# A change to a kernel

A Trainium2 kernel in raw Bass. Each change is traced through the code before it is run; then its result is given, and at the end why.

## The inputs

From the reference program:

~~~python
D_MODEL = 1024
BATCH = 1
SEQ = 1024
DEPTH = 1
GLA_HEADS = 4
GLA_DK = 64
GLA_DV = 128
GLA_RANK = 16
GLA_GATE_TEMP = 16.0
GLA_CHUNK = 64
GLA_WIDTH = GLA_HEADS * GLA_DV
DIFF_HEADS = 4
DIFF_DH = 64
DIFF_DV = 2 * DIFF_DH
DIFF_WIDTH = DIFF_HEADS * DIFF_DV
Q_BLOCK = 128
MIX_WIDTH = GLA_WIDTH + DIFF_WIDTH
REL_BUCKETS = 32
REL_MAX_DIST = 128
D_FF = 2816
CONV_WIDTH = 3
N_MOD = 6
EPS = 1e-6
IN_SIZES = (
    GLA_HEADS * GLA_DK,
    GLA_HEADS * GLA_DK,
    GLA_WIDTH,
    GLA_WIDTH,
    GLA_RANK,
    GLA_RANK,
    DIFF_HEADS * 2 * DIFF_DH,
    DIFF_HEADS * 2 * DIFF_DH,
    DIFF_WIDTH,
)
IN_TOTAL = sum(IN_SIZES)
_first_inputs = first_inputs
_narrow_inputs = first_inputs
DEPTH_2 = 2
GRID_W = 64
CTX_LEN = 256
MIX_WIDTH_2 = D_MODEL
S5_WIDTH = (3 * MIX_WIDTH_2) // 4
FNET_WIDTH = MIX_WIDTH_2 - S5_WIDTH
S5_H = 16
S5_GROUPS = S5_WIDTH // S5_H
S5_P = 64
FNET_GROUPS = 4
FNET_GW = FNET_WIDTH // FNET_GROUPS
POOL_WIDTH = MIX_WIDTH_2 // 2
CONV_K = 3
def setup_inputs(seed=0):
    out = dict(first_inputs(seed))
    for name, value in second_inputs(seed + 1).items():
        if name != "x":
            out[name + "_2"] = value
    return out
def setup_inputs(seed=0):
    import zlib
    import numpy as np
    out = dict(_drawn_inputs(seed))
    spreads = {}
    factors = {'diff_lambda_q1': 30.656,
     'diff_lambda_q2': 8.0,
     'ctx_2': 64.0,
     'c_ctx_2': 64.0,
     'norm_g_2': 8.0,
     'ada_b_2': 3.869,
     's5_lam_re_2': 64.0,
     's5_lam_im_2': 37.728,
     's5_log_step_2': 58.92,
     's5_b_re_2': 49.072,
     's5_b_im_2': 43.24,
     's5_c_re_2': 53.624,
     's5_c_im_2': 50.536,
     's5_d_2': 7.824,
     's5_glu_w_2': 2.905,
     's5_glu_b_2': 42.532,
     'pool_scale_2': 41.186,
     'final_g_2': 8.005}
    for name, (base, spread) in spreads.items():
        noise = np.random.default_rng([zlib.crc32(name.encode()), seed]).standard_normal(out[name].shape)
        drawn = base * np.exp(spread * noise) if base else spread * noise
        out[name] = __import__('jax').numpy.asarray(drawn.astype(out[name].dtype))
    for name, factor in factors.items():
        out[name] = (out[name] * factor).astype(out[name].dtype)
    return out
~~~

## The kernel

This version passes the check below. Parts that the changes do not touch are left out, as marked.

~~~python
import numpy as np
import concourse.bass as bass
from concourse import mybir
from contextlib import ExitStack
F32 = mybir.dt.float32
F32R = mybir.dt.float32r
ACT = mybir.ActivationFunctionType
ALU = mybir.AluOpType
P = 128
D = 1024
L = 1024
KD = D // P
LC = 256
LS = LC + L
BANK = 512
EPS = 1e-6
HEADS = 4
DK = 64
CHUNK = 64
NCHUNK = L // CHUNK
TT = L // P
# ... lines 22 to 24 left out
LINE = 2 * L
# ... lines 26 to 29 left out
GROUPS = 48
SH = 16
SP_ = 64
CT = 8
# ... lines 34 to 36 left out
GB = 6
MB = 3
SLOTS = CT + 2
# ... lines 40 to 46 left out
VEC = {}
_at = 0
for _name, _n in VEC_SIZES:
    VEC[_name] = _at
# ... lines 51 to 54 left out
CONST = {}
_at = 0
for _name, _n in CONST_SIZES:
    CONST[_name] = _at
# ... lines 59 to 63 left out
def in_pairs(engine, n, body, after_first=lambda: None):
# ... lines 65 to 88 left out
        self.hi_ready = ctx.enter_context(nc.semaphore("w_hi_ready"))
        self.split = ctx.enter_context(nc.semaphore("w_split"))
# ... lines 91 to 97 left out
        self.taken = 0
def project(nc, st, name, weights, n, kb, rhs_hi, rhs_lo, tokens, evacuator, evacuate, store=None, before=(), beside=None, stats=None,
            after=None, ahead=(), tail=None, late=False, early=0, vector_low=False, warm=0, open_gate=None, following=None):
    base, loads, taken, ready = st.strips, tuple(st.loads), st.taken, st.ready
# ... lines 102 to 107 left out
    with ExitStack() as ctx:
        ps = [ctx.enter_context(nc.psum_tensor(f"ps_{name}{s}", [P, banks * BANK], F32)) if s == 0 or (stats is None and open_gate is None) else
              (stats.last_ps if stats is not None else open_gate.room)
              for s in range(2)]
# ... lines 112 to 115 left out
        def _(sp):
# ... lines 117 to 130 left out
            def put(i):
                if store.back is not None and i:
                    take_back(i - 1)
                sp.wait_ge(st.evacuated, taken + i + 1)
# ... lines 135 to 160 left out
        def _(act):
# ... lines 162 to 173 left out
            def settle(i):
                if evacuator == "scalar":
                    take_out(act, i)
                if stats is not None:
                    act.wait_ge(st.evacuated, taken + i + 1)
# ... lines 179 to 219 left out
        def _(dve):
# ... lines 221 to 240 left out
            for i in range(n):
# ... lines 242 to 255 left out
                if after is not None:
                    dve.wait_ge(st.evacuated, taken + i + 1)
# ... lines 258 to 261 left out
        def _(pe):
# ... lines 263 to 286 left out
            for i in range(2, n):
                pe.wait_ge(st.split, base + i + 1)
                pe.wait_ge(st.evacuated, taken + i - 1)
# ... lines 290 to 318 left out
class StripPairs:
# ... lines 320 to 323 left out
    KH = KD // 2
    def __init__(self, nc, st, ctx, name, n, inputs, places):
        self.nc, self.st, self.n, self.inputs, self.places = nc, st, n, inputs, places
        self.sums = [ctx.enter_context(nc.sbuf_tensor(f"{name}_sum{s}", [P, BANK], F32))[:, :] for s in range(3)]
        self.kept, self.u2, self.u3 = (ctx.enter_context(nc.sbuf_tensor(f"{name}_{t}", [P, BANK], F32))[:, :] for t in ("kept", "u2", "u3"))
# ... lines 329 to 341 left out
        at = (self.PRODUCTS * q + m - (2 if self.closing(q, m) else 0)) % 4
# ... lines 343 to 417 left out
class PairInputs:
    KH = KD // 2
# ... lines 420 to 431 left out
    def first(self, dve):
        v, half, of = self.nc.vector, self.KH, self.norm.scaled_half
        t1, t2, t3 = (t[2] for t in (self.t1, self.t2, self.t3))
        v.tensor_tensor(self.rise[:, :], self.norm.shift[:, half:KD], self.norm.shift[:, 0:half], ALU.subtract).then_inc(self.formed, 1)
        v.tensor_tensor(t1, of(1, 0), of(0, 0), ALU.subtract).then_inc(self.formed, 1)
# ... lines 437 to 443 left out
    def fourth(self, dve):
        half, of = self.KH, self.norm.scaled_half
# ... lines 446 to 449 left out
    def high(self, act, which):
# ... lines 451 to 454 left out
        of = self.norm.scaled_half(0, self.KH) if which == 3 else to[2]
        self.nc.scalar.copy(to[0], of).then_inc(self.high_ready, 1)
    def low_of(self, dve, which):
        to, at = {2: (self.t2, 1), 3: (self.t3, 3), 1: (self.t1, 2), 4: (self.t4, 4)}[which]
# ... lines 459 to 462 left out
        of = self.norm.scaled_half(0, self.KH) if which == 4 else to[2]
        self.nc.vector.tensor_tensor(low, of, high.bitcast(F32), ALU.subtract).then_inc(self.low_ready, 1)
# ... lines 465 to 467 left out
def odd_mixer(nc, g, st, x, rhs_hi, rhs_lo, y, work, before, inputs, ahead, open_gate, spilled):
    S = 4
# ... lines 470 to 473 left out
    n, N = len(ALONE), len(PAIRS)
    FIRST_B, FIRST_Z = S, S + 2
    units = [g.dram[w][j] for w, j in ALONE] + list(ahead)
    base, loads, taken = st.strips, tuple(st.loads), st.taken
    room = work[:, 0:S, :].rearrange("p a t -> p (a t)")
    pad, win = room[:, 0:PADDED], [room[:, (1 + s) * PADDED:(2 + s) * PADDED] for s in range(2)]
    at = -(-3 * PADDED // 64) * 64
# ... lines 481 to 483 left out
    taps = lambda k, j: g.vecs[:, VEC["conv_w2"] + 4 * k + j:VEC["conv_w2"] + 4 * k + j + 1]
    halves = (slice(0, BANK), slice(BANK, L))
    with ExitStack() as ctx:
        ps = [ctx.enter_context(nc.psum_tensor("ps_odd0", [P, L], F32)), open_gate.room, before.rms.last_ps, before.rms.ps]
# ... lines 488 to 518 left out
        def _(sp):
# ... lines 520 to 522 left out
            for a, b in ((0, 0), (8, L - 8)):
                sp.dma_start(edges[:, :, a:a + 8], g.dram["pool_inv"][:, b:b + 8].unsqueeze(0).to_broadcast([P, S, 8])).then_inc(loaded, 16)
# ... lines 525 to 527 left out
            sp.wait_ge(st.evacuated, taken)
# ... lines 529 to 544 left out
        def _(act):
# ... lines 546 to 560 left out
            def take_pool(s):
                act.wait_ge(multiplied, s + 1)
                at = VEC["pool_scale"] + s
                nc.scalar.mul(y[:, s, :], ps_pool[:, :], g.vecs[:, at:at + 1]).then_inc(pool_taken, 1)
            def silu(q, s):
                here = out(q)[s]
                if s == 0:
                    act.wait_ge(pairs.added, 5 * q + 5)
                nc.scalar.activation(here, here, ACT.Silu).then_inc(activated, 1)
            def pad_strip(s):
                act.wait_ge(st.evacuated, taken + s + 1)
# ... lines 572 to 581 left out
            def middle_tap(j):
# ... lines 583 to 589 left out
                nc.scalar.mul(conv[j], y[:, S + j, :], taps(1, j)).then_inc(tapped, 1)
# ... lines 591 to 667 left out
        def _(pe):
# ... lines 669 to 689 left out
            for q in range(N):
                for m in range(StripPairs.PRODUCTS):
                    if q == 0:
                        inputs.wait(pe, m)
                        if m == 0:
                            pe.wait_ge(st.evacuated, taken + 1)
                        if m == 4:
                            pe.wait_ge(st.evacuated, taken + 2)
# ... lines 698 to 706 left out
            pe.wait_ge(st.evacuated, taken + S)
            keep_warm(nc, st.g, ps[3][:, 0:2 * P], 4)
        @block.vector
        def _(dve):
# ... lines 711 to 742 left out
            def gate(k, of):
# ... lines 744 to 746 left out
                nc.vector.tensor_tensor(y[:, k, :], y[:, k, :], of, ALU.mult).then_inc(gated, 1)
            def path(q, h):
                to, of = y[:, S + q, halves[h]], pairs.u2 if h else pairs.u3
                if h == 0:
                    dve.wait_ge(pairs.copied, 2 * q + 2)
                nc.vector.tensor_tensor(to, to, of, ALU.mult).then_inc(pathed, 1)
# ... lines 753 to 894 left out
        self.ps = psum
# ... lines 896 to 913 left out
        for ready, at, a in ((self.nm.half_out, self.half0 + 1, 0), (out[0], out[1], BANK)):
# ... lines 915 to 929 left out
    def mean(self, dve, ps=None):
# ... lines 931 to 943 left out
        for ready, at, x, tiles, first, stop in (
                (self.nm.added, self.added0 + k, self.acc, range(self.tiles), True, False),
                (self.nm.half_squared, self.half0 + 1, self.sq[k % 2], range(self.tiles // 2), False, False),
                (self.nm.squared, self.strips0 + k + 1, self.sq[k % 2], range(self.tiles // 2, self.tiles), False, True)):
# ... lines 948 to 981 left out
        self.nc, self.g, self.nm, self.x, self.ps, self.sq, self.acc = nc, g, nm, x, psum, squares, acc
# ... lines 983 to 1008 left out
        at = self.HALVES[h]
# ... lines 1010 to 1013 left out
        at = self.HALVES[h]
# ... lines 1015 to 1020 left out
        at = h * BANK + h * self.TILES
# ... lines 1022 to 1046 left out
class SplitHalves(Part):
# ... lines 1048 to 1058 left out
        self.strips, self.taken, self.loaded = st.strips, st.taken, st.loads[1]
# ... lines 1060 to 1077 left out
        at = self.rms.HALVES[h]
# ... lines 1079 to 1086 left out
        at = self.rms.HALVES[h]
# ... lines 1088 to 1110 left out
    def scalar(self, act):
# ... lines 1112 to 1115 left out
        act.wait_ge(st.evacuated, self.taken)
# ... lines 1117 to 1154 left out
        at = (1 - h) * KD + k
# ... lines 1156 to 1289 left out
        self.nc, self.st, self.k, self.ps, self.function, self.bias, self.out, self.other = nc, st, k, ps, function, bias, out, other
# ... lines 1291 to 1297 left out
        self.nc.scalar.activation(self.ps, self.ps, self.function, bias=self.bias).then_inc(self.activated, 1)
# ... lines 1299 to 1304 left out
        self.nc, self.k, self.out, self.both = nc, k, out, z
# ... lines 1306 to 1314 left out
    def __init__(self, x, dram, loaded, scalar_reads=False, behind=None):
        self.behind = behind
        self.x, self.dram, self.loaded, self.scalar_reads = x, dram, loaded, scalar_reads
# ... lines 1318 to 1350 left out
NPAR = sum(a * b for _, (a, b) in PAR_SIZES)
def par_views(par):
    views, at = {}, 0
# ... lines 1354 to 1357 left out
class S5Parameters:
# ... lines 1359 to 1364 left out
        def tile(name, cols, dt=F32):
            return ctx.enter_context(nc.sbuf_tensor(name, [P, cols], dt))[:, :]
        self.nc, self.g, self.f, self.par = nc, g, f, par
# ... lines 1368 to 1456 left out
    def raise_powers(self, dve):
# ... lines 1458 to 1460 left out
        for doubling, m in enumerate((1, 2, 4)):
            re, im = self.power(m)
            shape = [P, m, GROUPS]
# ... lines 1464 to 1496 left out
    def place_powers(self, pool):
# ... lines 1498 to 1504 left out
        for rows, ahead in ((lower, True), (upper, False)):
# ... lines 1506 to 1508 left out
            for c, name in enumerate(("pw_b_re", "pw_b_im")):
                here = out[name][rows, :, ::-1] if ahead else out[name][rows, :, :]
# ... lines 1511 to 1513 left out
    def place_inputs(self, pool, half):
# ... lines 1515 to 1517 left out
        tmp = self.wide_tmp.rearrange("p (g h) -> p g h", h=SH)
# ... lines 1519 to 1522 left out
        at = 3 + 3 * half
        pool.wait_ge(by_pool, at)
        v.tensor_tensor(out[to], x, wide(self.f_re), ALU.mult).then_inc(by_pool, 1)
        v.tensor_tensor(tmp, y, wide(self.f_im), ALU.mult).then_inc(by_pool, 1)
        pool.wait_ge(by_pool, at + 2)
        v.tensor_tensor(out[to], out[to], tmp, op).then_inc(by_pool, 1)
def front(nc, g, st, nm, lam, x_in, mixed, cond):
    PIECES = 4
    HALF = KD // 2 * BANK
    with ExitStack() as ctx:
# ... lines 1533 to 1543 left out
        row = [ctx.enter_context(nc.sbuf_tensor(f"ada_row{s}", [P, BANK], F32)) for s in range(PIECES)]
        select = ctx.enter_context(nc.sbuf_tensor("ada_select", [P, 3], F32))
        ps = [ctx.enter_context(nc.psum_tensor(f"ps_ada{s}", [P, BANK], F32)) for s in range(PIECES)]
# ... lines 1547 to 1555 left out
        def _(sp):
            sp.dma_start(g.vecs[:, :], g.dram["vecs"]).then_inc(consts_loaded, 16)
            sp.dma_start(g.consts[:, :], g.dram["consts"]).then_inc(consts_loaded, 16)
# ... lines 1559 to 1569 left out
        def _(act):
# ... lines 1571 to 1585 left out
            for i in range(PIECES):
                act.wait_ge(half_done, 2 * i + 2)
                nc.scalar.copy(row[i][:, :], ps[i][:, :]).then_inc(row_ready, 1)
# ... lines 1589 to 1621 left out
        def _(dve):
# ... lines 1623 to 1625 left out
            for j in range(4):
                at = CONST["ident"] + 32 * j
                nc.vector.tensor_copy(select[32 * j:32 * j + 32, :], g.consts[32 * j:32 * j + 32, at:at + 3]).then_inc(selected, 1)
# ... lines 1629 to 1639 left out
def projections(nc, g, st, x_in, qk, fwd, mixed, kst_tok, decay, norm, hi, lo, cond, image_stored):
# ... lines 1641 to 1647 left out
    PIECES = 8
# ... lines 1649 to 1661 left out
    with ExitStack() as ctx:
        dec_w = ctx.enter_context(nc.sbuf_tensor("dec_w", [64, 2 * P], F32))
        ps = [ctx.enter_context(nc.psum_tensor(f"ps_in{s}", [P, L], F32)) for s in range(2)]
# ... lines 1665 to 1689 left out
        ident = g.consts[:, CONST["ident"]:CONST["ident"] + P]
# ... lines 1691 to 1723 left out
        def _(act):
# ... lines 1725 to 1731 left out
            def first_half(r, s, d):
# ... lines 1733 to 1736 left out
                nc.scalar.activation(z, ps_z, ACT.Identity, bias=g.vecs[:, at:at + 1]).then_inc(z_placed, 1)
# ... lines 1738 to 1838 left out
        def _(dve):
            def weigh(p):
                if p >= 2:
                    dve.wait_ge(summed, p - 1)
                for k in range(KD):
                    h = 2 * p + k // 4
                    here = w[h % 4][:, (k % 4) * BANK:(k % 4 + 1) * BANK]
# ... lines 1846 to 1848 left out
                    if k == 0:
                        nc.vector.tensor_scalar(acc[p % 2], here, by, None, ALU.mult).then_inc(weighted, 1)
                    else:
                        dve.wait_ge(weighted, KD * p + k)
                        nc.vector.scalar_tensor_tensor(acc[p % 2], here, by, acc[p % 2], ALU.mult, ALU.add).then_inc(weighted, 1)
            def modulate():
                at = 4 * FIRST
                dve.wait_ge(summed, PIECES)
                nc.vector.tensor_tensor(g.mod[:, at:at + 4 * PIECES, 0], ps_mod,
                                        g.vecs[:, VEC["b_ada"] + at:VEC["b_ada"] + at + 4 * PIECES], ALU.add).then_inc(modulated, 1)
# ... lines 1859 to 1925 left out
def gla_mixer(nc, g, mixed, kd, vtok, qk, fwd, kst_tok, decay, states):
# ... lines 1927 to 1930 left out
    with ExitStack() as ctx:
# ... lines 1932 to 1962 left out
        ident = g.consts[:, CONST["ident"]:CONST["ident"] + P]
        masks = g.consts[:, CONST["mask_fwd"]:CONST["mask_fwd"] + 2 * P].unsqueeze(1).to_broadcast([P, 2, 2 * P])
        block = ctx.enter_context(nc.Block())
        def gated_qk(d, s, h):
            row, by_dir = slice(DK * h, DK * h + DK), qk if d else fwd
            return by_dir[row, s, :], by_dir[row, 2 + s, :]
# ... lines 1969 to 2001 left out
        def _(pool):
            for h in range(HEADS):
                pool.wait_ge(silu_ready, h + 1)
                nc.gpsimd.tensor_scalar(mixed[:, h, :], mixed[:, h, :], g.vecs[:, VEC["gla_norm"] + h:VEC["gla_norm"] + h + 1],
                                        None, ALU.mult).then_inc(gate_ready, 1)
        @block.tensor
        def _(pe):
            def update(u):
# ... lines 2010 to 2012 left out
                for n in range(HALF * half, HALF * half + HALF):
                    tile, row, at = n // 2, CHUNK * (n % 2), (n // 2 % 4) * P
                    for h in range(2):
                        last = nc.tensor.matmul(ps_update[u][DK * h:DK * h + DK, n % 2, at:at + P],
                                                kst_tok[c][row:row + CHUNK, tile * P + DK * h:tile * P + DK * h + DK],
                                                vtok[row:row + CHUNK, tile, 2 * (c % 2) + h, :], start=True, stop=True)
# ... lines 2019 to 2029 left out
            def outputs(n):
# ... lines 2031 to 2041 left out
                for d in range(2):
                    for c in range(2):
                        for h in range(2):
                            row, tok = slice(DK * h, DK * h + DK), t * P + c * CHUNK
                            last = nc.tensor.matmul(o[c * CHUNK:(c + 1) * CHUNK, h, at:at + P], gated_qk(d, s, h)[0][:, tok:tok + CHUNK],
                                                    states[row, 2 * d + s, 2 * t + c, :], start=False, stop=(d == 1))
                last.then_inc(done, 1)
            def turn(b):
                pe.wait_ge(scaled, b + 1)
                for j in range(2):
                    for h in range(2):
                        last = nc.tensor.transpose(ps_o[b % 2][:, h, j * P:(j + 1) * P], o_n[b % 2][:, h, j, :], ident)
# ... lines 2054 to 2071 left out
        def _(dve):
# ... lines 2073 to 2097 left out
            def scale(b):
# ... lines 2099 to 2103 left out
                by = rs[:, 4 * b:4 * b + 4].rearrange("p (h j) -> p h j", h=2).unsqueeze(3).to_broadcast([P, 2, 2, P])
                nc.vector.tensor_tensor(o_n[b % 2][:, :, :, :], slots(b).rearrange("p h (j v) -> p h j v", j=2), by,
                                        ALU.mult).then_inc(scaled, 1)
            def gate(b):
                s, at = 2 * b // TT, (2 * b % TT) * P
                here = mixed[:, 2 * s:2 * s + 2, at:at + 2 * P]
# ... lines 2110 to 2112 left out
                nc.vector.tensor_tensor(here, slots(b), here, ALU.mult).then_inc(gated, 1)
# ... lines 2114 to 2134 left out
class BiasLine:
# ... lines 2136 to 2145 left out
    def tensor(self, pe, ps):
        pe.wait_ge(self.loaded, 32)
        for i, a in enumerate(range(0, LINE, BANK)):
            last = self.nc.tensor.matmul(ps[32 * i:32 * i + HEADS, 0:BANK], self.table[:, :], self.onehot[:, a:a + BANK], start=True, stop=True)
        last.then_inc(self.looked_up, 1)
    def scalar(self, act, ps):
        act.wait_ge(self.looked_up, 1)
        for i, a in enumerate(range(0, LINE, BANK)):
# ... lines 2154 to 2157 left out
def bias_image(g, engine, image_stored, piece):
    t, h = piece // HEADS, piece % HEADS
    rows = bass.AP(tensor=g.dram["line"].tensor, offset=h * LINE + L - P - t * P, ap=[[LINE, 1], [1, P], [1, L]])
    engine.dma_start(g.dram["bias"][h:h + 1, t * P:(t + 1) * P, :], rows).then_inc(image_stored, 16)
def diff_lambda(nc, g, lam, ctx):
    rows = ctx.enter_context(nc.sbuf_tensor("lambda_rows", [P, 4, DK], F32))
# ... lines 2164 to 2168 left out
    def load(act):
        act.dma_start(rows[:, :, :].rearrange("p a d -> p (a d)"), g.dram["lambda"].to_broadcast([P, 4 * DK])).then_inc(loaded, 16)
# ... lines 2171 to 2173 left out
    def vector(dve):
        dve.wait_ge(loaded, 16)
        for j in range(2):
            if j:
                dve.wait_ge(by_dve, j)
            nc.vector.tensor_tensor_reduce(prod[:, :], rows[:, 2 * j, :], rows[:, 2 * j + 1, :], 1.0, 0.0,
# ... lines 2180 to 2185 left out
class Positions(Part):
    def __init__(self, nc, g, ctx, room):
        self.nc, self.g = nc, g
        self.row, self.part, self.step = room[:, 0, :].bitcast(mybir.dt.int32), room[:, 1, :].bitcast(mybir.dt.int32), room[:, 2:4, :]
        self.loaded = g.early("pos_loaded")
        self.by_dve = g.early("pos_by_dve")
    def sync(self, sp):
        sp.dma_start(self.row, self.g.dram["positions"]).then_inc(self.loaded, 16)
    def vector(self, dve):
# ... lines 2195 to 2197 left out
        v.tensor_scalar(part[:, :], self.row[:, :], 12, None, ALU.arith_shift_right).then_inc(by_dve, 1)
# ... lines 2199 to 2201 left out
        v.tensor_scalar(part[:, :], self.row[:, :], 4095, None, ALU.bitwise_and).then_inc(by_dve, 1)
# ... lines 2203 to 2212 left out
def general_bias(nc, g, image_stored):
# ... lines 2214 to 2216 left out
    with ExitStack() as ctx:
        def tile(name, shape, dt=F32):
            return ctx.enter_context(nc.sbuf_tensor(name, shape, dt))
# ... lines 2220 to 2231 left out
        def _(sp):
            uneven = sp.value_load(g.uneven[0:1, 0:1], min_val=0, max_val=1)
            with sp.If(uneven > 0):
                sp.dma_start(pos_k[:, :], g.dram["positions"].to_broadcast([P, L])).then_inc(loaded, 16)
                sp.dma_start(pos_q[:, :], g.dram["pos_columns"]).then_inc(loaded, 16)
                sp.dma_start(table[:, :, :].rearrange("p b h -> p (b h)"), g.dram["rel_row"].to_broadcast([P, BUCKETS * HEADS])).then_inc(loaded, 16)
                sp.dma_start(edges[:, :], g.dram["edges"].to_broadcast([P, EDGES])).then_inc(loaded, 16)
# ... lines 2239 to 2244 left out
        def _(dve):
            v = nc.vector
            uneven = dve.value_load(g.uneven[0:1, 0:1], min_val=0, max_val=1)
            with dve.If(uneven > 0):
                dve.wait_ge(loaded, 64)
                for i, (pos, part, hi, lo) in enumerate(((pos_k, part_k, k_hi, k_lo), (pos_q, part_q, q_hi, q_lo))):
# ... lines 2251 to 2282 left out
def diff_attention(nc, g, st, mixed, kd, vtok, lam, image_stored):
    N = HEADS * TT
    base, loads = st.strips, tuple(st.loads)
    with ExitStack() as ctx:
        def tile(name, shape):
            return ctx.enter_context(nc.sbuf_tensor(name, shape, F32))
        def pair(name, shape):
            return [tile(f"{name}{s}", shape) for s in range(2)]
# ... lines 2291 to 2310 left out
        taken = g.early("att_taken")
# ... lines 2312 to 2317 left out
        ident = g.consts[:, CONST["ident"]:CONST["ident"] + P]
        TILES = (slice(0, (HEADS - 1) * TT), slice((HEADS - 1) * TT, N))
# ... lines 2320 to 2326 left out
        def _(sp):
            sp.wait_ge(image_stored, 16 * TT * HEADS)
            rows = g.dram["bias"].rearrange("h r k -> (h r) k")
            for n in range(N):
                if n >= 2:
                    sp.wait_ge(biased, 2 * n - 2)
                sp.dma_start(bias[n % 2][:, :], rows[n * P:(n + 1) * P, :]).then_inc(bias_loaded[n % 2], 16)
# ... lines 2334 to 2348 left out
        def _(pe):
            def scores(n):
                h = n // TT
                pe.wait_ge(q_ready, n + 1)
                for half in range(2):
                    if n:
                        pe.wait_ge(biased, 2 * n - 1 + half)
                    for i in range(2):
                        row, piece = slice(DK * i, DK * i + DK), half ^ (i * n % 2)
                        at = piece * BANK
                        last = nc.tensor.matmul(ps_s[:, score_bank(n, i, piece), :], qs[n % 2][row, :], kd[row, h, at:at + BANK],
                                                start=True, stop=True)
                last.then_inc(scored, 1)
            def turn(n):
# ... lines 2363 to 2365 left out
                for k in range(TT):
                    last = nc.tensor.transpose(ps_t[:, k, :], a[n % 2][:, k * P:(k + 1) * P], ident)
                last.then_inc(turned, 1)
            def multiply(n):
                h = n // TT
                pe.wait_ge(copied, n + 1)
                if n:
                    pe.wait_ge(taken, n)
# ... lines 2374 to 2376 left out
            def turn_head(h):
# ... lines 2378 to 2380 left out
                for t in range(TT):
                    last = nc.tensor.transpose(ps_s[:, 2 * (h % 2) + t // 4, t % 4 * P:t % 4 * P + P], o[:, h * TT + t, :], ident)
# ... lines 2383 to 2397 left out
        def _(act):
# ... lines 2399 to 2403 left out
            def square(n):
                act.wait_ge(taken, n + 1)
# ... lines 2406 to 2411 left out
            def place(h):
                act.wait_ge(turned_back, h + 1)
                nc.scalar.mul(mixed[:, HEADS + h, :].rearrange("p (t c) -> p t c", c=P)[:, :, ::-1],
                              ps_s[:, 2 * (h % 2):2 * (h % 2) + 2, :].rearrange("p a (t c) -> p (a t) c", c=P),
                              g.vecs[:, VEC["diff_norm"]:VEC["diff_norm"] + 1]).then_inc(placed, 1)
# ... lines 2417 to 2438 left out
        def _(dve):
# ... lines 2440 to 2459 left out
            def take(n):
                dve.wait_ge(summed, n + 1)
                nc.vector.tensor_copy(o[:, n, :], ps_o[n % 2]).then_inc(taken, 1)
# ... lines 2463 to 2477 left out
            def scale(h):
                rows = slice(h * TT, (h + 1) * TT)
                if h == 0 or h == HEADS - 1:
                    dve.wait_ge(taken, rows.stop)
                nc.vector.tensor_tensor(o[:, rows, :], o[:, rows, :], fac[:, rows].unsqueeze(2).to_broadcast([P, TT, P]),
# ... lines 2483 to 2491 left out
                    join(n - 1)
                if n == N:
                    factor(0)
                    scale(0)
                if n == N + 1:
                    scale(1)
            scale(2)
            mean(1)
            factor(1)
            scale(HEADS - 1)
    st.ready = 2
class ChunksBack:
    def __init__(self, nc, g, ctx, u, norm, spilled, most, last):
        self.nc, self.g, self.u, self.norm, self.spilled, self.most, self.last = nc, g, u, norm, spilled, most, last
    def load(self, sp, i):
        if i == 0:
            sp.wait_ge(self.spilled, 16)
            sp.wait_ge(self.norm.nm.scaled, self.norm.split.scaled0 + KD)
        n = P // SH
        rows = self.g.dram["u"][i * P:(i + 1) * P, :, :]
        for j in range(CT):
            sp.dma_start(self.u[j * SH:(j + 1) * SH, i * n:(i + 1) * n, :], rows[:, j, :].rearrange("(g h) c -> h g c", h=SH)).then_inc(self.most if i < K5 - 1 else self.last, 16)
    def wait_stored(self, engine):
        engine.wait_ge(self.stored, 16 * (K5 // 2))
    def load_last(self, sp):
        self.wait_stored(sp)
        self.load(sp, K5 - 1)
    def wait_most(self, pe):
        pe.wait_ge(self.most, 16 * CT * (K5 - 1))
    def wait_last(self, pe):
        pe.wait_ge(self.last, 16 * CT)
# ... lines 2523 to 2528 stand in the diff
        self.nc, self.g = nc, g
# ... lines 2530 to 2537 stand in the diff
        self.tapped = g.middle("s5_tapped")
        self.bt_out = g.middle("s5_bt_out")
        self.taken = g.middle("s5_taken")
        self.cp_stored = g.middle("s5_cp_stored")
        self.bt_stored = g.middle("s5_bt_stored")
        self.taps_stored = g.middle("s5_taps_stored")
    def groups(self, name, b):
        return self.of[name][:, b * MB:(b + 1) * MB, :]
    def store_cp(self, sp, b):
        half = slice((b % 2) * MB, (b % 2 + 1) * MB)
        sp.wait_ge(self.by_pool, self.OPS * (b + 1))
        sp.dma_start(self.g.dram["cp"][b // 2, :, :, half, :], self.cp[:, :, :, 1:1 + CT, :].rearrange("p c i e h -> p c i (e h)")
                     ).then_inc(self.cp_stored, 16)
    def store_rest(self, sp, b):
        sp.wait_ge(self.bt_out, b + 1)
        sp.dma_start(self.g.dram["bt"][b // 2, b % 2, :, :], self.bt[:, :, :, :].rearrange("p c i n -> p (c i n)")).then_inc(self.bt_stored, 16)
# ... lines 2554 to 2571 stand in the diff
        t = self.tmp[:, 0:MB * steps * SH].rearrange("p (g j h) -> p g j h", j=steps, h=SH)
        wide = lambda name: self.groups(name, b).unsqueeze(2).to_broadcast(shape)
        stretched = lambda name: self.groups(name, b).unsqueeze(3).to_broadcast(shape)
        pool.wait_ge(self.by_pool, at)
        v.tensor_tensor(out, wide(xa), stretched(ya), ALU.mult).then_inc(self.by_pool, 1)
        v.tensor_tensor(t, wide(xb), stretched(yb), ALU.mult).then_inc(self.by_pool, 1)
        pool.wait_ge(self.by_pool, at + 2)
        v.tensor_tensor(out, out, t, op).then_inc(self.by_pool, 1)
    def pool_first(self, pool, b):
        if b:
            pool.wait_ge(self.turned, b)
        self.product(pool, b, self.bp[:, 0], self.OPS * b, ("bb_re", "pw_b_re"), ("bb_im", "pw_b_im"), ALU.subtract, CT)
    def pool_second(self, pool, b):
        self.product(pool, b, self.bp[:, 1], self.OPS * b + 3, ("bb_re", "pw_b_im"), ("bb_im", "pw_b_re"), ALU.add, CT)
        if b:
            pool.wait_ge(self.tapped, b)
            pool.wait_ge(self.cp_stored, 16 * b)
        self.product(pool, b, self.cp[:, 0], self.OPS * b + 6, ("c_re", "pw_x_re"), ("c_im", "pw_x_neg"), ALU.add, SLOTS)
    def pool_third(self, pool, b):
        self.product(pool, b, self.cp[:, 1], self.OPS * b + 9, ("c_re", "pw_x_neg"), ("c_im", "pw_x_re"), ALU.subtract, SLOTS)
# ... lines 2592 to 2598 stand in the diff
            for i in range(MB):
                last = self.nc.tensor.transpose(self.turned_view(ps)[:, c, i, :], self.bp[:, c, i].rearrange("p j h -> p (j h)"),
                                                self.g.consts[:, CONST["ident"]:CONST["ident"] + P])
        last.then_inc(self.turned, 1)
    def take_turned(self, act, b, ps):
        act.wait_ge(self.turned, b + 1)
        if b:
# ... lines 2606 to 2616 stand in the diff
    def take_taps(self, dve, b, ps):
        v = self.nc.vector
# ... lines 2619 to 2633 stand in the diff
    BOTH = 4
    QUARTERS = 4 * PIECES
    WIDE = 2 * BANK
    def __init__(self, nc, g, ctx, cond, w):
        self.nc, self.g, self.cond = nc, g, cond
        self.w = w
        self.acc = [ctx.enter_context(nc.sbuf_tensor(f"ada2_acc{s}", [P, 2, BANK], F32)) for s in range(2)]
        self.loaded = [ctx.enter_context(nc.semaphore(f"ada2_loaded{s}")) for s in range(2)]
        self.weighted = ctx.enter_context(nc.semaphore("ada2_weighted"))
        self.summed = ctx.enter_context(nc.semaphore("ada2_summed"))
        self.modulated = ctx.enter_context(nc.semaphore("ada2_modulated"))
    def conds(self, p):
        return 2 if p < self.BOTH else 1
    def ops(self, q):
        return sum(2 * self.conds(i // 4) for i in range(q))
    def mods(self, p):
        return sum(self.conds(i) for i in range(p))
    def load(self, sp, q):
        if q >= 2:
            sp.wait_ge(self.weighted, self.ops(q - 1))
        sp.dma_start(self.w[q % 2], self.g.dram["w_ada"][self.FIRST + q // 4, :, (q % 4) * self.WIDE:(q % 4 + 1) * self.WIDE]
                     ).then_inc(self.loaded[q % 2], 16)
    def weigh(self, dve, q):
        p, v = q // 4, self.nc.vector
        dve.wait_ge(self.loaded[q % 2], 16 * (q // 2) + 16)
        if q % 4 == 0 and p >= 2:
            dve.wait_ge(self.summed, p - 1)
        for kk in range(2):
            k = 2 * (q % 4) + kk
            here = self.w[q % 2][:, kk * BANK:(kk + 1) * BANK]
            for c in range(self.conds(p)):
                acc, by = self.acc[p % 2][:, c, :], self.cond[:, k, 1 + c:2 + c]
                if k == 0:
                    v.tensor_scalar(acc, here, by, None, ALU.mult).then_inc(self.weighted, 1)
                else:
                    dve.wait_ge(self.weighted, self.ops(q) + self.conds(p) * (kk - 1) + c + 1)
                    v.scalar_tensor_tensor(acc, here, by, acc, ALU.mult, ALU.add).then_inc(self.weighted, 1)
    def finished(self, q):
        return (q + 1) // 4
    def columns(self, ps, p, c):
        at = MB * P + 8 * (p % 2) + 4 * c
# ... lines 2675 to 2682 left out
    def modulate(self, dve, p, ps):
        dve.wait_ge(self.summed, p + 1)
        at = 4 * (self.FIRST + p)
        for c in range(self.conds(p)):
            self.nc.vector.tensor_tensor(self.g.mod[:, at:at + 4, 1 + c], self.columns(ps, p, c),
                                         self.g.vecs[:, VEC["b_ada"] + at:VEC["b_ada"] + at + 4], ALU.add).then_inc(self.modulated, 1)
# ... lines 2689 to 2724 left out
def gated_ffn(nc, g, st, x, hi, lo, ps_dn, before, t_gate, t_val, a_hi, a_lo, mats, ada, ahead, ps_up, context, into, early):
# ... lines 2726 to 2729 left out
    ONES = g.ones[:, 0:1].to_broadcast([P, D])
# ... lines 2731 to 2741 left out
    with ExitStack() as ctx:
# ... lines 2743 to 2752 left out
        def tap(which, j):
            at = VEC["conv_w"] + which * 2 * KF + j
            return g.vecs[:, at:at + 1]
        @block.sync
        def _(sp):
            ada.load(sp, 0)
            ada.load(sp, 1)
            for i in range(2, n + 2):
# ... lines 2761 to 2770 left out
                if i >= 10 and i % 3 == 1 and (i - 10) // 3 < mats.N:
                    mats.store_lags(sp, (i - 10) // 3, range(6, CT))
# ... lines 2773 to 2797 left out
        def _(pe):
            def up(i, which, ks):
                for k in ks:
                    for part, (w, r) in enumerate(((st.hi, hi), (st.hi, lo), (st.lo, hi))):
# ... lines 2802 to 2806 left out
            def down_products(j, k, start=True, stop=True):
                i, p = down_unit(j), j % 2
                for part, (w, r) in enumerate(((st.hi, a_hi), (st.hi, a_lo), (st.lo, a_hi))):
# ... lines 2810 to 2841 left out
            for j in range(1, KF):
                pe.wait_ge(st.split, base + gate_unit(j) + 1)
                pe.wait_ge(tapped, 4 * j - 2)
                if 2 <= j <= mats.N + 1:
                    pe.wait_ge(mats.taken, 2 * (j - 1))
# ... lines 2847 to 2882 left out
        def _(act):
# ... lines 2884 to 2887 left out
            def centre(j, which, t):
# ... lines 2889 to 2894 left out
                at = VEC["conv_b"] + col
                nc.scalar.activation(t[:, :], ps_up[which][:, :], ACT.Identity, scale=tap(1, col),
                                     bias=g.vecs[:, at:at + 1]).then_inc(centred, 1)
# ... lines 2898 to 2933 left out
        def _(dve):
# ... lines 2935 to 2951 left out
            def taps(j, which, t):
# ... lines 2953 to 2960 left out
            for j in range(KF):
                if 0 < j < KF - 1:
                    accumulate(j - 1)
                taps(j, 0, t_gate)
# ... lines 2965 to 2976 left out
                taps(j, 1, t_val)
# ... lines 2978 to 2995 left out
class IntoBlockTwo:
    BY_POOL = KD // 2
    def __init__(self, nc, g, ctx, x, first, second, sq, spilled):
# ... lines 2999 to 3002 left out
        self.row = sq[0][0:1, :]
# ... lines 3004 to 3007 left out
    def add_code(self, engine, k):
        rows = self.g.consts[:, CONST["pos_row"]:CONST["pos_row"] + 64].rearrange("p (k r) -> p k r", r=16)
        cols = self.g.consts[:, CONST["pos_col"]:CONST["pos_col"] + 256].rearrange("p (k c) -> p k c", c=64)
        grid = self.x[:, k, :].rearrange("p (r c) -> p r c", c=64)
        code = (rows[:, k, :].unsqueeze(2) if k < KD // 2 else cols[:, k - KD // 2, :].unsqueeze(1)).to_broadcast([P, 16, 64])
# ... lines 3013 to 3018 left out
    def vector(self, dve):
# ... lines 3020 to 3022 left out
        for k in range(KD):
            self.nc.vector.scalar_tensor_tensor(self.x[:, k, :], self.x[:, k, :], self.g.vecs[:, VEC["final_norm"] + k:VEC["final_norm"] + k + 1],
# ... lines 3025 to 3029 left out
        self.nc.vector.tensor_copy(self.row[:, BANK:L], self.second.ps[0:1, BANK:L]).then_inc(self.row_by_dve, 1)
# ... lines 3031 to 3036 left out
    def squares(self, act):
# ... lines 3038 to 3041 left out
        self.nc.scalar.copy(self.row[:, 0:BANK], self.second.ps[0:1, 0:BANK]).then_inc(self.row_by_act, 1)
        self.second.root(act)
    def counts(self, pe):
# ... lines 3045 to 3054 left out
        for j in range(second.tiles):
            last = self.nc.tensor.matmul(self.first.ps[:, j:j + 1], self.row[:, j * P:(j + 1) * P], self.g.ones[0:1, 0:1], start=True, stop=True)
# ... lines 3057 to 3061 left out
class ContextNorm:
# ... lines 3063 to 3105 left out
    def place(self, pe, ps):
        pe.wait_ge(self.inverted, 2)
        for j in range(LC // P):
            last = self.nc.tensor.matmul(ps[:, j * P:(j + 1) * P], self.cols[:, j:j + 1].to_broadcast([P, P]),
                                         self.g.consts[:, CONST["ident"]:CONST["ident"] + P], start=True, stop=True)
        last.then_inc(self.spread, 1)
    def apply(self, dve, ps):
        v = self.nc.vector
        dve.wait_ge(self.spread, 1)
        v.tensor_tensor(self.xc, self.xc, ps[:, 0:LC].unsqueeze(1).to_broadcast([P, KD, LC]), ALU.mult).then_inc(self.scaled, 1)
# ... lines 3116 to 3119 left out
class SplitContext(Part):
    def __init__(self, nc, ctx, xc, hi, lo):
        self.nc, self.xc, self.hi, self.lo = nc, xc, hi, lo
        self.high = ctx.enter_context(nc.semaphore("context_high"))
        self.low = ctx.enter_context(nc.semaphore("context_low"))
# ... lines 3125 to 3136 left out
def bt_rooms(lo, hi):
    return [r[:, MB * k:MB * k + MB, 0:LC] for r in (lo, hi) for k in range(2)]
def load_bt(nc, g, engine, b, room, loaded):
    return engine.dma_start(room, g.dram["bt"].rearrange("b k p n -> (b k) p n")[bass.ds(b, 1), :, :]
                            .rearrange("a p (r n) -> p (a r) n", n=LC)).then_inc(loaded, 16)
def scan_and_outputs(nc, g, f, st, u, hist, hi, lo, over_hi, over_lo, back, bt_loaded, spare):
    N, UP = GROUPS // GB, GROUPS // MB
    S = 2
    n = S + KD
    base, loads, taken = st.strips, tuple(st.loads), st.taken
# ... lines 3147 to 3163 left out
    tap_room = [free_lo[:, 6 + s, 0:GB * P].unsqueeze(1) for s in range(2)] + [u_f[:, 0:GB * P // LC, :]]
# ... lines 3165 to 3169 left out
    def cp_of(s, c, i):
        at = (c * GB + i) * P
        n = cp_room[s].shape[-1]
        return cp_room[s][:, at // n, at % n:at % n + P]
    def taps_of(s, i):
        n = tap_room[s].shape[-1]
# ... lines 3176 to 3178 left out
    def update_matrix(b, c, i):
        at = (c * MB + i) * P
        return (room if b >= slots else first_room)[b % slots][:, at // LC, at % LC:at % LC + P]
    def u_tile(i, t, width=P):
        at = t * P
        return u_f[:, i * PER + at // LC, at % LC:at % LC + width]
    with ExitStack() as ctx:
        t1 = ctx.enter_context(nc.sbuf_tensor("s5_t1", [P, 2, GROUPS], F32))
        t2 = ctx.enter_context(nc.sbuf_tensor("s5_t2", [P, 2, GROUPS], F32))
# ... lines 3188 to 3213 left out
        lower, upper = slice(0, SP_), slice(SP_, P)
        STEPS = NC5 - 1
        LEVELS = NCTX.bit_length() - 1
# ... lines 3217 to 3219 left out
        wide = 2 * GROUPS
        rows = [low[:, j // 2, j % 2 * wide:j % 2 * wide + wide].rearrange("p (c g) -> p c g", c=2) for j in range(2 * (LEVELS - 1) + 3)]
        squares = rows[2 * (LEVELS - 1):]
        powers = [tuple(a[:, :].rearrange("p (c g) -> p c g", c=2) for a in (f.a1, f.a2))] + [
            (rows[2 * j], rows[2 * j + 1]) for j in range(LEVELS - 1)]
# ... lines 3225 to 3228 left out
        def _(sp):
# ... lines 3230 to 3236 left out
            for i in range(2 * S):
                row = slice(64 * (i % 2), 64 * (i % 2) + 64)
                sp.dma_start(fw[row, i // 2, 64 * (i % 2):64 * (i % 2) + 64], g.dram["fnet_w"][i]).then_inc(w_loaded, 16)
            def put(j, s):
                sp.wait_ge(st.evacuated, taken + j + (S + 1))
# ... lines 3242 to 3259 left out
            def load(b):
                s = b % ROOMS
                sp.dma_start(cp_room[s], g.dram["cp"][b].rearrange("p c i n -> p (c i n)").rearrange("p (r t) -> p r t", t=cp_room[s].shape[-1])
                             ).then_inc(loaded[s], 16)
                sp.dma_start(tap_room[s], g.dram["toeplitz"][b].rearrange("p i n -> p (i n)").rearrange("p (r t) -> p r t", t=tap_room[s].shape[-1])
# ... lines 3265 to 3307 left out
        def _(pe):
            def strip_products(i, s, first):
                pe.wait_ge(st.split, base + i + 1)
                if not first:
                    pe.wait_ge(st.evacuated, taken + i - 1)
# ... lines 3313 to 3342 left out
            pe.wait_ge(st.evacuated, taken + n - 1)
# ... lines 3344 to 3358 left out
            pe.wait_ge(st.evacuated, taken + n)
# ... lines 3360 to 3397 left out
        def of(rows, a, b, c):
            return hist[rows, a:a + NLAT, c, bass.ds(b * GB, GB)].rearrange("p n i -> p i n")
        @block.scalar
        def _(act):
# ... lines 3402 to 3447 left out
            def batch(b, s, turn, first):
                if not first:
                    act.wait_ge(done, b - 1)
                nc.scalar.copy(states[s][lower, 0, :, :], of(lower, NCTX, b, 0)).then_inc(gathered[0], 1)
# ... lines 3452 to 3529 left out
class LoadGelu(Part):
# ... lines 3531 to 3540 left out
    def sync(self, sp):
        chunks = self.g.dram["y"].rearrange("p g c -> (p g c)").rearrange("(t k p c) -> k p t c", t=CT, p=P, c=NLAT)
        for k in range(K5):
            sp.dma_start(self.ya[:, k, :].rearrange("p (t c) -> p t c", t=CT), chunks[k]).then_inc(self.loaded[k], 16)
# ... lines 3545 to 3553 left out
    def vector(self, dve):
        dve.wait_ge(self.nm.half_high, self.half0 + 1)
        self.low(0, slice(0, NLAT // 2)).then_inc(self.nm.half_split, 1)
        dve.wait_ge(self.nm.hi_ready, self.split0 + 1)
        self.low(0, slice(NLAT // 2, NLAT)).then_inc(self.nm.split, 1)
        for k in range(1, K5):
            dve.wait_ge(self.nm.hi_ready, self.split0 + k + 1)
            self.low(k, slice(0, NLAT)).then_inc(self.nm.split, 1)
def store_output(nc, g, st, x, rms):
    with ExitStack() as ctx:
# ... lines 3564 to 3585 left out
        def _(act):
            act.wait_ge(st.evacuated, st.taken)
# ... lines 3588 to 3602 left out
def build(nc, dram, stop=None):
    g, f = Tiles(), Tiles()
    g.dram = dram
    whole = ExitStack()
    with whole:
        def tile(ctx, name, shape, dt=F32, side="left"):
            return ctx.enter_context(nc.sbuf_tensor(name, shape, dt, side=side))
        def semaphore(name):
            return whole.enter_context(nc.semaphore(name))
        g.vecs = tile(whole, "vecs", [P, NVEC])
        tile(whole, "edge", [P, EDGE], side="right")
        g.consts = tile(whole, "consts", [P, NCONST])
# ... lines 3615 to 3643 left out
        def into(out, at=0):
# ... lines 3645 to 3648 left out
        g.dram["toeplitz"] = nc.dram_tensor("scratch_toeplitz", (GROUPS // GB, P, GB, P), F32).ap()
# ... lines 3650 to 3693 left out
        par = tile(stepping, "s5_par", [P, whole_lines(NPAR)])[:, 0:NPAR]
# ... lines 3695 to 3712 left out
        with ExitStack() as ctx:
# ... lines 3714 to 3720 left out
            flat = xc[:, :, :].rearrange("p k t -> p (k t)")
# ... lines 3722 to 3766 left out
        with ExitStack() as ctx:
# ... lines 3768 to 3782 left out
            class GateInputs:
# ... lines 3784 to 3793 left out
                def vector(self, dve, i):
# ... lines 3795 to 3802 left out
                    nc.vector.tensor_tensor(by_step, by_step, ya[:, i, :].rearrange("p (t c) -> p c t", t=CT), ALU.mult).then_inc(gated, 1)
# ... lines 3804 to 3865 left out
    at = np.arange(P)
    same = (at[:, None] // CHUNK) == (at[None, :] // CHUNK)
# ... lines 3868 to 3881 left out
    both = np.stack([np.cos(turn), -np.sin(turn)]) / np.sqrt(L * 64.0)
# ... lines 3883 to 3942 left out
    dram = {n: nc.dram_tensor(f"in_{n}", v.shape, mybir.dt.int32 if v.dtype == np.int32 else F32, kind="ExternalInput").ap() for n, v in arrays.items()}
# ... lines 3944 to 3954 left out
~~~

## The check

Each version is built for the chip and then run in the instruction-level simulator with its race detector on. The run must end, and the outputs must be finite and agree with the reference within bounds. A version can fail by a data race, a semaphore race, a deadlock, NaN or inf, wrong values, a read of memory that it has not written, or a refusal by the build. The simulator fills memory that was never written with NaN and refuses most reads of bytes that still belong to an earlier tile. The race detector takes semaphore waits and drains, with what follows from them, as order. Queue order serves between TensorE's matmuls and transposes, except in the row-tile case below; on another engine it does not order a compute instruction's write after an earlier compute instruction's read, whatever the distance. It also counts as data races, when nothing orders them, two engines on one PSUM bank and 32-partition quadrant, reads included; two matmuls from different row tiles of one tiling mode into one bank and quadrant; and two Pool instructions in which different Q7 cores both read or both write the same 16 partitions, the cores being counted from each operand's start partition. A wait on an engine's compute instruction covers its earlier compute instructions. Most reads of SBUF or PSUM bytes last written under another tensor's name are refused, padding included.

## Change 1, to the kernel above

~~~diff
--- before.py
+++ after.py
@@ -2523,6 +2523,8 @@
 class StepMatrices:
     N = GROUPS // MB
     OPS = 12
+    STEP = 32
+    ROWS = MB * STEP
     def __init__(self, nc, g, ctx, room, par):
         def tile(name, shape):
             return ctx.enter_context(nc.sbuf_tensor(name, shape, F32))
@@ -2530,8 +2532,9 @@
         self.of = par_views(par)
         self.bp = tile("s5_bp", [P, 2, MB, CT, SH])
         self.cp = room[:, 0:2 * MB * SLOTS * SH].rearrange("p (c i e h) -> p c i e h", c=2, i=MB, h=SH)
-        self.bt, self.taps = tile("s5_bt", [P, 2, MB, P]), tile("s5_taps", [SH, MB, 2 * CT - 1, SH])
-        self.skip, self.tmp = tile("s5_skip", [SH, GROUPS, SH]), tile("s5_mat_tmp", [P, MB * SLOTS * SH])
+        self.bt, self.taps = tile("s5_bt", [P, 2, MB, P]), tile("s5_taps", [self.ROWS, 2 * CT - 1, SH])
+        self.skip, self.tmp = tile("s5_skip", [self.ROWS, self.N, SH]), tile("s5_mat_tmp", [P, MB * SLOTS * SH])
+        self.flat = {name: par[:, at:at + GROUPS * SH + SH] for name, at in (("bb_re", 0), ("bb_im", GROUPS * SH))}
         self.skipped = g.middle("s5_skipped")
         self.by_pool = g.middle("s5_by_pool")
         self.turned = g.middle("s5_turned")
@@ -2554,18 +2557,23 @@
         sp.wait_ge(self.taken, 2 * b + 2)
         self.store_lags(sp, b, range(0, 3))
     def store_lags(self, sp, b, lags):
-        groups = slice((b % 2) * MB, (b % 2 + 1) * MB)
         for j in lags:
-            sp.dma_start(self.g.dram["toeplitz"][b // 2, j * SH:(j + 1) * SH, groups, :],
-                         self.taps[:, :, CT - 1 - j:2 * CT - 1 - j, :].rearrange("p i e h -> p i (e h)")).then_inc(self.taps_stored, 16)
+            for i in range(MB):
+                sp.dma_start(self.g.dram["toeplitz"][b // 2, j * SH:(j + 1) * SH, (b % 2) * MB + i, :],
+                             self.taps[self.STEP * i:self.STEP * i + SH, CT - 1 - j:2 * CT - 1 - j, :].rearrange("p e h -> p (e h)")
+                             ).then_inc(self.taps_stored, 16)
     def all_stored(self, sp):
         sp.wait_ge(self.cp_stored, 16 * self.N)
         sp.wait_ge(self.bt_stored, 16 * self.N)
-        sp.wait_ge(self.taps_stored, 16 * CT * self.N)
+        sp.wait_ge(self.taps_stored, 16 * CT * MB * self.N)
     def make_skip(self, pool):
-        d = self.g.vecs[0:SH, VEC["s5_d"]:VEC["s5_d"] + GROUPS].unsqueeze(2).to_broadcast([SH, GROUPS, SH])
-        eye = self.g.consts[0:SH, CONST["ident"]:CONST["ident"] + SH].unsqueeze(1).to_broadcast([SH, GROUPS, SH])
-        self.nc.gpsimd.tensor_tensor(self.skip[:, :, :], d, eye, ALU.mult).then_inc(self.skipped, 1)
+        for i in range(MB):
+            at = self.STEP * i
+            rows, shape = slice(at, at + self.STEP), [self.STEP, self.N, SH]
+            d = self.g.vecs[rows, VEC["s5_d"] + i:VEC["s5_d"] + GROUPS:MB].unsqueeze(2).to_broadcast(shape)
+            eye = self.g.consts[rows, CONST["ident"] + at:CONST["ident"] + at + SH].unsqueeze(1).to_broadcast(shape)
+            self.nc.gpsimd.tensor_tensor(self.skip[rows, :, :], d, eye, ALU.mult).then_inc(self.skipped, 1)
+            pool.wait_ge(self.skipped, i + 1)
     def product(self, pool, b, out, at, x, y, op, steps):
         v, (xa, ya), (xb, yb) = self.nc.gpsimd, x, y
         shape = [P, MB, steps, SH]
@@ -2592,7 +2600,7 @@
     def turned_view(self, ps):
         return ps.rearrange("p (c n) -> p c n", c=2)[:, :, 0:MB * P].rearrange("p c (i n) -> p c i n", n=P)
     def tap_view(self, ps, d):
-        return ps[0:SH, d * BANK:d * BANK + MB * P].rearrange("p (i n) -> p i n", n=P)
+        return ps[0:self.ROWS, d * BANK:d * BANK + P]
     def turn(self, pe, b, ps):
         pe.wait_ge(self.by_pool, self.OPS * (b + 1))
         for c in range(2):
@@ -2606,11 +2614,12 @@
             act.wait_ge(self.bt_stored, 16 * b)
         self.nc.scalar.copy(self.bt[:, :, :, :], self.turned_view(ps)).then_inc(self.bt_out, 1)
     def tap(self, pe, b, ps):
-        for i in range(MB):
-            for c, name in enumerate(("bb_re", "bb_im")):
+        for c, name in enumerate(("bb_re", "bb_im")):
+            for i in range(MB):
                 for d, a in ((0, 0), (1, SLOTS - CT)):
-                    row = slice(SP_ * d, SP_ * d + SP_)
-                    last = self.nc.tensor.matmul(self.tap_view(ps, d)[:, i, :], self.of[name][row, b * MB + i, :],
+                    row, at = slice(SP_ * d, SP_ * d + SP_), (b * MB + i) * SH
+                    out = ps[self.STEP * i:self.STEP * i + self.STEP, d * BANK:d * BANK + P]
+                    last = self.nc.tensor.matmul(out, self.flat[name][row, at:at + self.STEP],
                                                  self.cp[row, c, i, a:a + CT, :].rearrange("p e h -> p (e h)"),
                                                  start=(c == 0), stop=(c == 1))
         last.then_inc(self.tapped, 1)
@@ -2619,15 +2628,15 @@
         kt = [self.tap_view(ps, d) for d in range(2)]
         dve.wait_ge(self.tapped, b + 1)
         if b:
-            dve.wait_ge(self.taps_stored, 16 * CT * b)
+            dve.wait_ge(self.taps_stored, 16 * CT * MB * b)
         else:
-            dve.wait_ge(self.skipped, 1)
-        v.tensor_copy(self.taps[:, :, CT:2 * CT - 1, :].rearrange("p g e h -> p g (e h)"), kt[0][:, :, SH:P])
-        v.tensor_copy(self.taps[:, :, 0:CT - 1, :].rearrange("p g e h -> p g (e h)"), kt[1][:, :, 0:P - SH])
-        here = self.taps[:, :, CT - 1, :]
-        v.tensor_tensor(here, kt[0][:, :, 0:SH], self.skip[:, b * MB:(b + 1) * MB, :], ALU.add).then_inc(self.taken, 1)
+            dve.wait_ge(self.skipped, MB)
+        v.tensor_copy(self.taps[:, CT:2 * CT - 1, :].rearrange("p e h -> p (e h)"), kt[0][:, SH:P])
+        v.tensor_copy(self.taps[:, 0:CT - 1, :].rearrange("p e h -> p (e h)"), kt[1][:, 0:P - SH])
+        here = self.taps[:, CT - 1, :]
+        v.tensor_tensor(here, kt[0][:, 0:SH], self.skip[:, b, :], ALU.add).then_inc(self.taken, 1)
         dve.wait_ge(self.taken, 2 * b + 1)
-        v.tensor_tensor(here, here, kt[1][:, :, P - SH:P], ALU.add).then_inc(self.taken, 1)
+        v.tensor_tensor(here, here, kt[1][:, P - SH:P], ALU.add).then_inc(self.taken, 1)
 class SecondAda:
     FIRST = 12
     PIECES = 12
~~~

### Trace

1. Hunks in order.
 - Constants: `STEP = 32`, `ROWS = MB * STEP` = 96.
 - Tiles: `s5_taps` [16, 3, 15, 16] becomes [96, 15, 16], `s5_skip` [16, 48, 16] becomes [96, 16, 16], and `self.flat` adds two slices of `par`.
 - `store_lags`: one DMA per lag and group on `taps_stored`. `all_stored`: its total is multiplied by MB.
 - `make_skip`: three Pool ops and waits on `skipped`.
 - `tap_view`, `tap`: outputs go to partitions 32i of two banks, columns 0..127, with c as the outer loop.
 - `take_taps`: 96 partitions, new thresholds, 2-D slices.

2. Space. `s5_taps` per partition was 3·15·16·4 = 2880 B and is now 960 B. `s5_skip` was 3072 B and is now 1024 B. Both shrink, so nothing can run out here.

3. Shapes of `flat`. With at = 0 and 768, each slice has 48·16+16 = 784 columns. In `tap`, at = (3b+i)·16. For b=0, i=0 it reads 0..31; for b=7, i=1 it reads 352..383; for b=15, i=2 it reads 752..783. The wanted 16 columns come first and 16 extra follow. Last group of bb_re: the extra columns are 768..783, the first group of bb_im. Last group of bb_im: the extra columns are 1536..1551 of `par`, belonging to the next parameter. Are they inside and written? `par` also holds c_re, c_im and the power tables named in `product`, so column 1551 exists, and every named table is read by Pool during these same batches. The order inside PAR_SIZES is left out, so the offsets 0 and 768 cannot be confirmed. `NPAR = sum(a * b ...)` and `par_views` with a running `at` fit a contiguous [groups, SH] table. The tensor name is the same, `s5_par`.

4. Matmul legality. Stationary is [64, 32], moving [64, 8·16=128], out `ps[32i:32i+32, d*512:d*512+128]`: 32 × 128. Rows start at 0 or 64, output partitions at 0, 32 or 64, all permitted tile positions. 128 fp32 columns fit in one bank.

5. Does the new order of c break accumulation? The sequence is c=0: (i0,d0), (i0,d1), (i1,d0) ... (i2,d1), then the same with c=1. On trn2 the PSUM page of the Trainium skill says a `first_mm` clears bits for the bank times the quadrants written. Group i has its own quadrant i and d its own bank, so start for i=1 clears quadrant 1 only, and the open sum in quadrant 0 survives. The c=1 matmul finds the bit set and adds. M = 32 fills its quadrant exactly, so no inactive partition is left. The six sums are separate.

6. Row tiles. Does any bank and quadrant receive both row tiles? d=0 uses rows 0..63 and bank 0; d=1 uses rows 64..127 and bank 1. Each bank sees one row tile from `tap`, as `row` and `d * BANK` share d. No pair meets.

7. Neighbours in these banks. `turned_view` covers all 128 partitions of both banks. `columns` puts the ada sums at column MB·P = 384 and up in bank 0, beside the taps' 0..127. Their matmul lines are left out. Do quadrants 1 and 2 expose something new? `take_turned` reads all partitions, and `modulate` adds the columns into all rows of `g.mod`. Each already includes quadrant 0, where the old taps were written, so any wait that orders those against quadrant 0 orders the entire instruction. PE's reuse is gated by `pe.wait_ge(mats.taken, 2 * (j - 1))`, and the increment reaching 2(b+1) is still on the last DVE read of `kt[1]`.

8. `take_taps` widths. kt[0][:,16:128] is 112 columns, taps[:,8:15,:] is 7·16 = 112. kt[1][:,0:112] to taps[:,0:7,:] is 112. `here` is [96,16], and kt[0][:,0:16], skip[:,b,:] and kt[1][:,112:128] are all [96,16]. Each op has one PSUM input. Starts are all partition 0. Rows 16..31, 48..63 and 80..95 carry the extra products; all 96 rows are written by PE (three times 32), so none is unwritten. These rows are never stored. `dve.wait_ge(self.taken, 2 * b + 1)` still orders the read of `here` after its write, and covers the two copies before it.

9. Stores. For j=0, e runs 7..14; for j=7, 0..7: eight slots, 128 columns, source [16,128], destination [16,128] at group (b%2)·3+i. Group 3b+i over GB=6 gives b//2 and that index. Correct mapping.

10. Counts. Lags 0..2 in `store_rest`, 6..7 in the printed call, 3..5 in a left-out place; eight lags times 3 gives 24 DMAs, 384 per batch. DVE at b=1 waits for 384, at b=8 for 3072, at b=15 for 5760; the end waits for 6144. Can a later batch fill the count early? Batch b stores wait for `taken` 2b+2, which follows DVE's wait on 384·b, so only finished batches and the current one count. The threshold equals everything issued so far. Nor is there a new cycle: SP issues at the same places with the same waits.

11. `make_skip`. The column slice s5_d+i : s5_d+48 : 3 gives 16 columns for i=0 (0..45), i=1 (1..46) and i=2 (2..47); entry b is group 3b+i, matching `skip[:, b, :]`. `eye` takes rows 32i.. and ident columns 32i..32i+15, so it is one where p-32i = h and zero in the upper 16 rows. Writes of 32 rows at 0, 32, 64 fill all 96 rows.

12. Pool cores. The op at partition 32 has core 0 on 32..47, where a full-height op has core 2. Could two such ops overlap? `pool.wait_ge(self.skipped, i + 1)` follows each, including the third, so later Pool ops are ordered. Ops before the first call are left out. DVE waits `skipped` ≥ 3 at b=0, which follows all three writes, and later batches inherit it.

13. Which values sit in `vecs` rows 32..47 and 64..79 of s5_d? Formerly only rows 0..15 were read. The new code needs d of h at row 32i+h. The packing is left out and the diff does not alter it. If it repeats with period 16 over 128 partitions, 32i+h gives h and the values are right; zeros below row 16 would give wrong skips for i=1, 2. `vecs` is loaded full height, so the rows are at least written. The printed lines show no fault.

14. Weighing. No race, count error or illegal operand follows from the printed lines. The riskiest new accesses are the `vecs` rows at 32 and 64, with no printed line closing their values, and the 16 columns past bb_im, held within `par` by the tables that follow. For PSUM, bank d with quadrant i closes the accumulation question. The forecast is a pass, with wrong values from the s5_d packing as the main alternative.

Verdict before the run: it passes the check (chance of passing: 80 in 100).

### Result

The version passed the check. It also gave the right result on a Trainium2 chip.

## Why change 1 passed

A near version failed with a data race:

~~~text
RaceCondition: Serialization hazard (Pool instruction with Q7 core 0 reading SBUF partitions 32-47 then Pool instruction with Q7 core 2 reading SBUF partitions 32-47): the earlier instruction is Pool instruction #92 and engine Pool is only synchronized with Pool instructions through #90 when the current instruction issues; two Q7 cores both reading, or both writing, the same 16 SBUF partitions at the same time can corrupt data and hang the Pool engine (seen on trn2 hardware). Make the Pool engine wait for the earlier instruction's completion before it issues the current one.
Earlier instruction:
[cut]
~~~

From that version to this one:

~~~diff
--- before.py
+++ after.py
@@ -2574,4 +2574,5 @@
             eye = self.g.consts[rows, CONST["ident"] + at:CONST["ident"] + at + SH].unsqueeze(1).to_broadcast(shape)
             self.nc.gpsimd.tensor_tensor(self.skip[rows, :, :], d, eye, ALU.mult).then_inc(self.skipped, 1)
+            pool.wait_ge(self.skipped, i + 1)
     def product(self, pool, b, out, at, x, y, op, steps):
         v, (xa, ya), (xb, yb) = self.nc.gpsimd, x, y
~~~

The easiest place to break is `make_skip`. Its ops for i=1 and i=2 start at partitions 32 and 64, and the Q7 cores are counted from there. So core 0 takes partitions 32-47 when i=1, while a full-height op starting at partition 0 gives 32-47 to core 2.

The added `pool.wait_ge(self.skipped, i + 1)` keeps this right. After i=0 it covers that op and earlier Pool work before the first shifted start. After i=2 it covers all three ops before later full-height work.

The near version lacks exactly that line. Its message names core 0, then core 2, both reading partitions 32-47, with Pool synchronized only through #90 while the earlier op is #92. #92 is likely the i=1 op. The later op is likely a full-height Pool op behind `make_skip` that starts at partition 0. For b=0 the `pool.wait_ge(self.by_pool, at)` in the first call of `product` asks for 0 and orders nothing. The three `make_skip` ops touch disjoint partitions, so they do not conflict with each other.

The deciding rule is in the stated check and the message: two different cores both reading the same 16 partitions need a completion wait between the instructions. The Trainium skill's GPSIMD page supports the base: consecutive Pool instructions are no barrier between cores.

The trace in hindsight. Step 12 decided it: it gave core 0 to partitions 32-47 for the shifted start, core 2 for a full-height op, and closed the pair with the wait after each op, the third included. It left earlier Pool ops open; the wait after i=0 covers them.

Step 3 rested on the unseen parameter order, step 13 on the unseen packing of `s5_d`, and step 10 on unprinted calls for lags 3..5 and their place in the SP queue. Step 7 rested on unprinted ada matmuls. The passing check settles those doubts for this version: values agree and no race was reported. The recounted totals stand: 384, 3072, 5760 and 6144.

To carry over. When a Pool operation is split into pieces starting at partitions other than 0, recount the Q7 cores from each operand's start, and look for a completion wait between each piece and every neighbouring Pool op that gives the same 16 partitions to another core.
